# A change to a kernel

A Trainium2 kernel in raw Bass. Each change is traced through the code before it is run; then its result is given, and at the end why.

## The inputs

From the reference program:

~~~python
D_MODEL = 1024
BATCH = 1
SEQ = 128
DEPTH = 2
DEC_BATCH = 1
DEC_SEQ = 512
PAST_LEN = 128
GRID_W = 64
Q_BLOCK = 128
ROPE_THETA = 10000.0
DIFF_HEADS = 4
DIFF_HEAD_DIM = 64
DIFF_V_DIM = 2 * DIFF_HEAD_DIM
DIFF_QK_WIDTH = DIFF_HEADS * 2 * DIFF_HEAD_DIM
DIFF_WIDTH = DIFF_HEADS * DIFF_V_DIM
GQA_HEADS = 8
GQA_KV_HEADS = 2
GQA_HEAD_DIM = 64
GQA_GROUP = GQA_HEADS // GQA_KV_HEADS
GQA_WIDTH = GQA_HEADS * GQA_HEAD_DIM
GQA_KV_WIDTH = GQA_KV_HEADS * GQA_HEAD_DIM
FOURIER_GROUPS = 4
FOURIER_GROUP_DIM = 128
FOURIER_WIDTH = FOURIER_GROUPS * FOURIER_GROUP_DIM
N_BRANCH = 3
BRANCH_WIDTH = 512
IN_SIZES = (DIFF_QK_WIDTH, DIFF_QK_WIDTH, DIFF_WIDTH, GQA_WIDTH, GQA_KV_WIDTH, GQA_KV_WIDTH,
            FOURIER_WIDTH, N_BRANCH * D_MODEL)
IN_COLS = sum(IN_SIZES)
PEER_HEADS = 8
PEER_KEYS = 128
PEER_EXPERTS = PEER_KEYS * PEER_KEYS
PEER_QUERY_DIM = 128
PEER_HALF = PEER_QUERY_DIM // 2
PEER_TOPK = 16
PEER_CHUNK = 128
DEEPNORM_ALPHA = (2 * DEPTH) ** 0.25
def setup_inputs(seed: int = 0) -> dict:
    key = jax.random.key(seed)
    ks = jax.random.split(key, 24)
    def nrm(k, shape, scale):
        return jax.random.normal(k, shape, jnp.float32) * scale
    d = D_MODEL
    return {
        'x_prompt': nrm(ks[0], (BATCH, SEQ, d), 1.0),
        'x_sample': nrm(ks[1], (DEC_BATCH, DEC_SEQ, d), 1.0),
        'cache_diff_k': nrm(ks[2], (DEC_BATCH, DEPTH, PAST_LEN, DIFF_HEADS, 2 * DIFF_HEAD_DIM), 1.0),
        'cache_diff_v': nrm(ks[3], (DEC_BATCH, DEPTH, PAST_LEN, DIFF_HEADS, DIFF_V_DIM), 1.0),
        'cache_gqa_k': nrm(ks[4], (DEC_BATCH, DEPTH, PAST_LEN, GQA_KV_HEADS, GQA_HEAD_DIM), 1.0),
        'cache_gqa_v': nrm(ks[5], (DEC_BATCH, DEPTH, PAST_LEN, GQA_KV_HEADS, GQA_HEAD_DIM), 1.0),
        'c': nrm(ks[6], (DEC_BATCH, d), 1.0),
        'c_ctx': nrm(ks[7], (d,), 1.0),
        'w_mod': nrm(ks[8], (DEPTH, d, 6 * d), 0.5 * d ** -0.5),
        'b_mod': nrm(ks[9], (DEPTH, 6 * d), 0.01),
        'w_in': nrm(ks[10], (DEPTH, d, IN_COLS), d ** -0.5),
        'diff_lam': nrm(ks[11], (DEPTH, 4, DIFF_HEAD_DIM), 0.1),
        'diff_norm_g': 1.0 + nrm(ks[12], (DEPTH, DIFF_V_DIM), 0.01),
        'q_norm_g': 1.0 + nrm(ks[13], (DEPTH, GQA_HEAD_DIM), 0.01),
        'k_norm_g': 1.0 + nrm(ks[14], (DEPTH, GQA_HEAD_DIM), 0.01),
        'w_branch': nrm(ks[15], (DEPTH, N_BRANCH, BRANCH_WIDTH, d), DEEPNORM_BETA * BRANCH_WIDTH ** -0.5),
        'w_out': nrm(ks[16], (DEPTH, d, d), DEEPNORM_BETA * d ** -0.5),
        'ln_g': 1.0 + nrm(ks[17], (DEPTH, 2, d), 0.01),
        'ln_b': nrm(ks[18], (DEPTH, 2, d), 0.01),
        'peer_wq': nrm(ks[19], (DEPTH, d, PEER_HEADS * PEER_QUERY_DIM), d ** -0.5),
        'peer_subkeys': nrm(ks[20], (DEPTH, PEER_HEADS, 2, PEER_KEYS, PEER_HALF), PEER_HALF ** -0.5),
        'peer_u': nrm(ks[21], (DEPTH, PEER_EXPERTS, d), d ** -0.5),
        'peer_v': nrm(ks[22], (DEPTH, PEER_EXPERTS, d), DEEPNORM_BETA),
    }
def setup_inputs(seed=0):
    import zlib
    import numpy as np
    out = dict(_drawn_inputs(seed))
    spreads = {}
    factors = {'cache_diff_k': 7.599,
     'cache_diff_v': 7.265,
     'cache_gqa_k': 8.0,
     'cache_gqa_v': 8.0,
     'b_mod': 3.993,
     'diff_lam': 8.0,
     'diff_norm_g': 8.0,
     'q_norm_g': 8.0,
     'k_norm_g': 5.68}
    for name, (base, spread) in spreads.items():
        noise = np.random.default_rng([zlib.crc32(name.encode()), seed]).standard_normal(out[name].shape)
        drawn = base * np.exp(spread * noise) if base else spread * noise
        out[name] = __import__('jax').numpy.asarray(drawn.astype(out[name].dtype))
    for name, factor in factors.items():
        out[name] = (out[name] * factor).astype(out[name].dtype)
    return out
~~~

## The kernel

This version passes the check below. Parts that the changes do not touch are left out, as marked.

~~~python
from contextlib import ExitStack
import concourse.bass as bass
from concourse import mybir
from concourse.alu_op_type import AluOpType as ALU
F32 = mybir.dt.float32
F32R = mybir.dt.float32r
U32 = mybir.dt.uint32
ACT = mybir.ActivationFunctionType
AX = mybir.AxisListType
P = 128
D = 1024
KC = D // P
LAYERS = 2
NT = 5
T = NT * P
TH = T // 2
# ... lines 17 to 19 left out
ALPHA = float((2 * LAYERS) ** 0.25)
# ... lines 21 to 23 left out
RING = 4
SLOT = 2048
MOD1, GQ, KV, DQ, DK, DV, FZ, DFT, MOD2 = 0, 8, 10, 11, 13, 15, 17, 19, 21
MERGE, OUT, SUB, WQA, WQB, PEER = 37, 55, 59, 60, 64, 68
NB = KEYS // 2
PER_LAYER = PEER + 2 * NB
POSITION = [n % RING for n in range(WQA)] + [(n - WQA) % 3 for n in range(WQA, PEER)] \
    + [n % RING for n in range(PEER, PER_LAYER)]
FILLS = [POSITION.count(p) for p in range(RING)]
# ... lines 33 to 50 left out
NS = 2
ND = NT - NS
TD = ND * P
D0 = NS * P
QUADS = P // 4
N_QUAD = ND * QUADS
N_SPLIT = 2 * NB
PARAM_DMAS = 4
EXPERTS = KEYS * KEYS
PHASES = 2 * NS
GB = 8
# ... lines 62 to 67 stand in the diff
    return l * per_layer + n
def trunk(nc, weights, u_rows, v_rows, consts, x_in, cond, bcol, rows, lnrows, cache_k, cache_v, x_wait,
          y, new_dk, new_dv, new_gk, new_gv, gate_matrix):
    ctx = ExitStack()
    with ctx:
        def sem(name):
            return ctx.enter_context(nc.semaphore(name))
# ... lines 75 to 77 left out
        def at(name, shape, offset, dt=F32):
            size = 1
            for s in shape:
                size *= s
            assert offset + size <= slab_floats, (name, offset, size)
            t = nc.alloc_sbuf_tensor_at(name, [P] + list(shape), dt, offset=slab_at + 4 * offset)
            return t, offset + -(-size // 8) * 8
# ... lines 85 to 88 left out
        sidx, _ = at("sidx", [NS, P], row_at, U32)
        sgate, _ = at("sgate", [NS, P], row_at + NS * P)
        bc, o = at("bc", [48], o)
        modc, o = at("modc", [48, 2], o)
        cnd, o = at("cnd", [KC, 2], o)
        cnds, o = at("cnds", [KC, 2], o)
        stats, o = at("stats", [NT, 2, 6], o)
# ... lines 96 to 99 left out
        lamw, o = at("lamw", [16], o)
# ... lines 101 to 106 left out
        ring, o = at("ring", [RING, SLOT], o)
        ht_at = o
        hT, o = at("hT", [KC, T], o)
        x_at = o
        x, o = at("x", [NT, D], o)
        gate2, o = at("gate2", [2, D], o)
        arena = o
        ring_lo, _ = at("ring_lo", [RING, SLOT], ring_at, F32R)
        hT_lo, _ = at("hT_lo", [KC, T], ht_at, F32R)
        h_hi, _ = at("h_hi", [KC, T], x_at, F32R)
# ... lines 117 to 120 left out
        qT, o = at("qT", [8, T], o)
# ... lines 122 to 125 left out
        fT, o = at("fT", [4, T], o)
        ck_at = o
        ckb, _ = at("ckb", [640], ck_at)
        qcur, o = at("qcur", [8, P], ck_at)
        tmp_at = o
        lamp, _ = at("lamp", [2, 64], tmp_at + 4096)
        xn, _ = at("xn", [2, D], tmp_at)
        sq, _ = at("sq", [2560], tmp_at)
        rot, _ = at("rot", [4, 1024], tmp_at)
        in_hi = [at("in_hi0", [SLOT], f_at, F32R)[0],
                 at("in_hi1", [SLOT], tmp_at + 4224, F32R)[0]]
        acs, _ = at("acs", [2, 2, 512], tmp_at)
# ... lines 138 to 141 left out
        mhi, t = at("mhi", [2, SLOT], ck_at, F32R)
        assert t <= tmp_at + 3840
        sg, t = at("sg", [2, T], tmp_at + 3840 + 2 * D)
        mtmp, t = at("mtmp", [T], t)
        otmp, t = at("otmp", [2, 256], t)
        oall, _ = at("oall", [NT, D], z_at)
        mT, _ = at("mT", [KC, T], z_at)
        brT, _ = at("brT", [8, T], q_at)
        diag, t = at("diag", [2, 2, KC, P], k_at)
        x_mix, t = at("x_mix", [NT, D], k_at)
        lnr, t = at("lnr", [2, D], t)
        assert t <= f_at
        mT_lo, _ = at("mT_lo", [KC, T], z_at, F32R)
        mT_hi, _ = at("mT_hi", [KC, T], q_at, F32R)
        gate1, _ = at("gate1", [2, D], tmp_at + 3840)
        mrow, _ = at("mrow", [1024], slab_floats - 1024)
# ... lines 158 to 169 stand in the diff
        si, o = at("si", [16, TOPK], o, U32)
        sif, o = at("sif", [16, TOPK], o)
        pv, o = at("pv", [8, TOPK], o)
        pi, o = at("pi", [8, TOPK], o, U32)
        pii, o = at("pii", [2, P], o, U32)
        pif, o = at("pif", [2, P], o)
        idx, o = at("idx", [3, P], o)
# ... lines 177 to 200 stand in the diff
        ropes = const[:, C_ROPES:C_ROPES + P].rearrange("p (t f) -> p t f", t=4)
        PS = ctx.enter_context(nc.psum_tensor("PS", [P, 8 * 512], F32))
        def bank(b, a=0, e=512):
            return PS[:, b * 512 + a:b * 512 + e]
        def two_banks(b, n):
            return PS[:, b * 512:(b + 2) * 512].rearrange("p (b n) -> p b n", b=2)[:, :, 0:n]
        slot_full = [sem(f"slot_full{i}") for i in range(RING)]
        setup = sem("setup")
        ring_free = sem("ring_free")
# ... lines 210 to 274 left out
        idxT_full = sem("idxT_full")
        idxT_ready = sem("idxT_ready")
        eq_ready = sem("eq_ready")
        oh_ready = sem("oh_ready")
        quad_full = sem("quad_full")
# ... lines 280 to 285 stand in the diff
        split_ready = sem("split_ready")
        h_full = sem("h_full")
        gelu_ready = sem("gelu_ready")
        g_loaded = [sem(f"g_loaded{i}") for i in range(2)]
        weighed = sem("weighed")
# ... lines 291 to 296 left out
        got_full = [sem(f"got_full{i}") for i in range(GB)]
        got_used = sem("got_used")
# ... lines 299 to 304 left out
        def wait_slot(eng, l, n, extra=0):
            p = POSITION[n]
            eng.wait_ge(slot_full[p], 16 * (l * FILLS[p] + POSITION[:n].count(p) + 1 + extra))
# ... lines 308 to 311 left out
        for n in range(3):
            for half in range(2):
                done = 8 * n + 4 * half
# ... lines 315 to 319 left out
        assert len(last_use) == PEER
# ... lines 321 to 328 left out
        def _(sp):
            def load(l, n):
                sp.dma_start(ring[:, POSITION[n], :],
                             weights[bass.ds(l * PER_LAYER + n, 1)].rearrange("o p f -> (o p) f")
                             ).then_inc(slot_full[POSITION[n]], 16)
            with sp.Fori(0, LAYERS) as l:
                for n in range(PEER + RING):
                    if n < RING:
                        if n in (0, RING - 1):
                            sp.wait_ge(ring_free, l * 2 + (1 if n == 0 else 2))
                    else:
                        before = max(k for k in range(n) if POSITION[k] == POSITION[n])
                        s, per, value = last_use[before]
                        sp.wait_ge(s, layer_at(l, per, value))
                    load(l, n)
                def load_g(b, u):
# ... lines 345 to 355 stand in the diff
                        if u % 2 == 0:
                            sp.wait_ge(h_full, l * (2 * NB) + i * 4 + 2 * (b2 + 2))
                        else:
                            sp.wait_ge(v_full, l * NB + i * 2 + (b2 + 1))
                        sp.dma_start(ring[:, (RING + 1 + u) % RING, :],
                                     weights[bass.ds(l * PER_LAYER + i * 4 + (PEER + RING + 1 + u), 1)]
                                     .rearrange("o p f -> (o p) f")
                                     ).then_inc(slot_full[(RING + 1 + u) % RING], 16)
                        if u % 2 == 0:
                            sp.wait_ge(weighed, l * NB + i * 2 + (b2 + 1))
                            load_g(i * 2 + (2 + b2), b2)
                for s in range(2 * NB - 3, 2 * NB):
                    old = s - RING
                    if old % 2:
                        sp.wait_ge(h_full, layer_at(l, 2 * NB, 2 * ((old + 1) // 2 + 1)))
                    else:
                        sp.wait_ge(v_full, layer_at(l, NB, old // 2))
                    load(l, PEER + s)
                    if s < 2 * NB - 1:
                        b = s - (2 * NB - 3) + NB - 2
                        sp.wait_ge(weighed, layer_at(l, NB, b - 1))
                        load_g(b, b % 2)
            sp.wait_ge(layer_done, LAYERS)
            sp.dma_start(y.rearrange("t p d -> p t d"), x[:, :, :]).then_inc(y_stored, 16)
            sp.wait_ge(y_stored, 16)
        @block.gpsimd
        def _(pool):
# ... lines 383 to 385 left out
            for l in range(LAYERS):
# ... lines 387 to 394 left out
                for k in range(N_IN):
                    p = POSITION[GQ + k]
                    pool.wait_ge(in_hi_ready, layer_at(l, N_IN, k + 1))
                    nc.gpsimd.tensor_tensor(ring_lo[:, p, :], ring[:, p, :], in_hi[k % 2][:, :].bitcast(F32),
                                            ALU.subtract).then_inc(in_lo_ready, 1)
# ... lines 400 to 408 left out
                with pool.Fori(0, ND) as t:
                    def gate_quad(i, u):
                        pool.wait_ge(eq_ready, l * N_QUAD + t * QUADS + i * 4 + (u + 1))
                        g = idxT[:, 2, bass.ds(i * 16 + 4 * u, 4)].unsqueeze(2).broadcast_to([P, 4, P])
                        nc.gpsimd.tensor_tensor(ohB[:, u % 2, :, :], ohE[:, u % 2, :, :], g, ALU.mult).then_inc(oh_ready, 1)
                    for u in range(4):
                        if u >= 2:
                            pool.wait_ge(quad_full, l * N_QUAD + t * QUADS + (u - 1))
                        gate_quad(0, u)
                    with pool.Fori(1, P // 16) as i:
# ... lines 419 to 425 stand in the diff
                        pool.wait_ge(got_used, layer_at(l, N_GATHER, n - GB + 1))
                    pool.indirect_dma_start(
                        out=got[:, n % GB, :], out_offset=None,
                        in_=u_rows[:, :] if phase % 2 == 0 else v_rows[:, :],
                        in_offset=bass.IndirectOffsetOnAxis(ap=sidx[:, phase // 2, k:k + 1], axis=0),
                    ).then_inc(got_full[n % GB], 16)
                for phase in range(PHASES):
                    if phase % 2 == 0:
                        pool.wait_ge(sidx_ready, layer_at(l, NS, phase // 2 + 1))
                    for k in range(P):
                        gather(phase, k)
                pool.wait_ge(setup, 48)
                pool.wait_ge(v_full, layer_at(l, NB, NB))
                pool.dma_start(lnr2[:, :, :], lnrows[l * 2 + 1:l * 2 + 2].rearrange("o a n -> (o a n)")
# ... lines 440 to 442 left out
        def _(pe):
# ... lines 444 to 450 left out
            with pe.Fori(0, LAYERS) as l:
                def three(out, a_hi, a_lo, b_hi, b_lo, first, final):
                    mm(out, a_hi, b_hi, start=first, stop=False)
                    mm(out, a_hi, b_lo, start=False, stop=False)
                    return mm(out, a_lo, b_hi, start=False, stop=final)
                def modulation(slot, out, extra=0):
                    wait_slot(pe, l, slot, extra)
                    w = ring[:, slot % RING, :].rearrange("p (k n) -> p k n", k=KC)
                    group(out, [(cnds[:, c, :], w[:, c, :]) for c in range(KC)]).then_inc(mod_full, 1)
# ... lines 460 to 484 left out
                def project(k):
                    pe.wait_ge(in_lo_ready, layer_at(l, N_IN, k + 1))
                    w_hi = in_hi[k % 2][:, :].rearrange("p (k n) -> p k n", k=KC)
                    w_lo = ring_lo[:, POSITION[GQ + k], :].rearrange("p (k n) -> p k n", k=KC)
# ... lines 489 to 673 left out
                for k in range(4):
# ... lines 675 to 677 left out
                    for t in range(NT):
# ... lines 679 to 681 left out
                        for c in range(KC):
                            if j == 0:
                                pe.wait_ge(mT_lo_ready, layer_at(l, KC, c + 1))
                            last = three(bank(j % 4, 0, 256), mT_hi[:, c, t * P:t * P + P], mT_lo[:, c, t * P:t * P + P],
                                         w_hi[:, c, :], w_lo[:, c, :], c == 0, c == KC - 1)
# ... lines 687 to 689 left out
                keys = ring[:, POSITION[SUB], 0:1024].rearrange("p (h n) -> p h n", h=HEADS)
# ... lines 691 to 698 left out
                def query(j, cols, w, toks):
                    if j >= 4:
                        pe.wait_ge(q_ready, layer_at(l, N_Q, j - 3))
                    for n, c0 in enumerate(cols):
                        size = toks.stop - toks.start
                        last = group(bank(4 + j % 4, n * size, n * size + size),
                                     [(w[:, c, c0:c0 + P], hT[:, c, toks]) for c in range(KC)])
                    last.then_inc(q_full, 1)
                for k in range(4):
                    wait_slot(pe, l, WQA + k)
                    w = ring[:, POSITION[WQA + k], :].rearrange("p (c n) -> p c n", c=KC)
# ... lines 710 to 715 left out
                for k in range(4):
                    wait_slot(pe, l, WQB + k)
                    w = ring[:, POSITION[WQB + k], :].rearrange("p (c n) -> p c n", c=KC)
                    for hh in range(2):
                        query(4 + 2 * k + hh, (hh * P,), w, slice(P, T))
                pe.wait_ge(q_ready, layer_at(l, N_Q, N_Q))
                for t in range(NS):
                    for h in range(2):
                        for c in range(4):
                            last = turn(bank(4 + 2 * t + h, c * P, c * P + P), hT[:, 4 * h + c, t * P:t * P + P])
                        last.then_inc(htok_full, 1)
                pe.wait_ge(htok_ready, layer_at(l, 2 * NS, 2 * NS))
                for t in range(1, NS + 1):
                    score_tile(t)
                def expand_tile(t, final=False):
                    pe.wait_ge(idx_ready, l * ND + t + 1)
# ... lines 732 to 734 left out
                    if not final:
                        score_tile(t + (NS + 1))
                    with pe.Fori(0, P // 16) as i:
                        for u in range(4):
                            pe.wait_ge(oh_ready, l * N_QUAD + t * QUADS + i * 4 + (u + 1))
                            for k in range(4):
                                last = mm(bank(4 + u, k * P, k * P + P), ohA[:, u, k, :], ohB[:, u % 2, k, :],
                                          start=True, stop=True)
                            last.then_inc(quad_full, 1)
                with pe.Fori(0, ND - 1) as t:
                    expand_tile(t)
                expand_tile(ND - 1, final=True)
# ... lines 747 to 753 stand in the diff
                            pe.wait_ge(gelu_ready, l * (2 * NB) + b * 2 + (j - 1))
                        for c in range(KC):
                            last = three(bank(j, 0, TD), uh[:, c, j, :], ul[:, c, j, :],
# ... lines 757 to 763 stand in the diff
                        t, dh = n // 2, n % 2
                        for j in range(2):
                            last = three(bank(2 + n), W_hi[:, par, j, t * P:t * P + P],
                                         W_lo[:, par, j, t * P:t * P + P], vh[:, j, dh * 512:dh * 512 + 512],
                                         vl[:, j, dh * 512:dh * 512 + 512], first and j == 0, final and j == 1)
                    last.then_inc(v_full, 1)
                def split_wait(n):
                    pe.wait_ge(split_ready, l * N_SPLIT + n + 1)
                split_wait(0)
                up(0, PEER % RING, wait_gelu=False)
# ... lines 774 to 795 left out
                down(NB - 1, 3, 1, final=True)
        @block.scalar
        def _(act):
# ... lines 799 to 801 left out
            used = lamw[:, 11:12]
            nc.scalar.copy(used, const[:, 0:1]).then_inc(tile_expanded, 1)
            with act.Fori(0, LAYERS) as l:
# ... lines 805 to 807 left out
                def modulate(part, tiles):
                    for t in tiles:
                        s = 0 if t == 0 else 1
                        for h in range(2):
                            j = 10 * part + 2 * t + h
                            act.wait_ge(xT_full, layer_at(l, N_HT, j + 1))
                            for c in range(4):
                                k = 4 * h + c
                                q = 24 * part + k
                                last = A(hT[:, k, t * P:t * P + P], bank(4 + j % 4, c * P, c * P + P), ACT.Identity,
# ... lines 818 to 828 left out
                A(lamw[:, 2:4], lamw[:, 0:2], ACT.Exp).then_inc(lam_exp, 1)
                def in_slot_hi(k):
                    if k < N_IN:
                        wait_slot(act, l, GQ + k)
                        nc.scalar.copy(in_hi[k % 2][:, :], ring[:, POSITION[GQ + k], :]).then_inc(in_hi_ready, 1)
# ... lines 834 to 839 left out
                for t in range(NT):
                    nc.scalar.copy(h_hi[:, :, t * P:t * P + P], hT[:, :, t * P:t * P + P]).then_inc(h_hi_ready, 1)
# ... lines 842 to 891 left out
                def dft_out2(k):
# ... lines 893 to 896 left out
                    else:
                        nc.scalar.copy(fT[:, k - 1, P:T], src).then_inc(f2_ready, 1)
# ... lines 899 to 940 left out
                for w, dst in enumerate((gate1, gate2)):
# ... lines 942 to 945 left out
                act.dma_start(x_mix[:, :, :], x_wait[bass.ds(l, 1)].rearrange("o t p d -> p (o t) d")).then_inc(x_back, 16)
# ... lines 947 to 953 left out
                def slot_hi(g):
                    wait_slot(act, l, split_slot(g))
                    nc.scalar.copy(mhi[:, g % 2, :], ring[:, split_slot(g) % RING, :]).then_inc(mhi_ready, 1)
# ... lines 957 to 985 left out
                def query_tile(t):
                    cols = slice(t * P, t * P + P) if isinstance(t, int) else bass.ds(t * P, P)
                    nc.scalar.copy(qcur2[:, :, :], qT2[:, :, cols]).then_inc(qcur2_ready, 1)
                def copy_scores(t):
                    act.wait_ge(sc_full, l * NT + t + 1)
                    nc.scalar.copy(score[:, :, :].rearrange("p s n -> p (s n)"), PS[:, 0:2048]).then_inc(score_ready, 1)
                def pick_tile(t):
                    query_tile(t + 1)
# ... lines 994 to 999 stand in the diff
                    act.wait_ge(best_ready, l * NT + t + (NS + 1))
                    A(pw[:, :, :], pv[:, :, :], ACT.Exp).then_inc(exp_ready, 1)
                    act.wait_ge(idxT_full, l * ND + t + 1)
                    nc.scalar.copy(idxT[:, :, :].rearrange("p a n -> p (a n)"), bank(4, 0, 3 * P)).then_inc(idxT_ready, 1)
# ... lines 1004 to 1009 stand in the diff
                        with act.Fori(0, 4) as i:
                            for u in range(4):
                                act.wait_ge(quad_full, l * N_QUAD + t * QUADS + i * 4 + (16 * half + u + 1))
# ... lines 1013 to 1022 stand in the diff
                copy_scores(0)
                modulate(1, range(1, NT))
                for j in range(4, N_Q):
                    act.wait_ge(q_full, layer_at(l, N_Q, j + 1))
                    nc.scalar.copy(qT2[:, j - 4, P:T], bank(4 + j % 4)).then_inc(q_ready, 1)
                for t in range(NS):
                    for h in range(2):
                        act.wait_ge(htok_full, layer_at(l, 2 * NS, 2 * NS))
                        nc.scalar.copy(hT[:, 4 * h:4 * h + 4, t * P:t * P + P],
                                       bank(4 + 2 * t + h).rearrange("p (c n) -> p c n", c=4)).then_inc(htok_ready, 1)
                act.drain()
                for t in range(NS):
                    pick_tile(t)
                expand_tile(0, first=True)
# ... lines 1037 to 1048 stand in the diff
                        if buf_wait and j == 0:
                            act.wait_ge(weighed, l * NB + b)
                        A(act_g[:, j, :], bank(j, 0, TD), ACT.Gelu).then_inc(gelu_ready, 1)
                def weight_hi(b, par):
                    act.wait_ge(weighed, l * NB + b + 1)
# ... lines 1054 to 1056 left out
                def picked_gelu(s):
                    act.wait_ge(picked_ready, layer_at(l, NS, s + 1))
                    A(weight[:, :], picked[:, :], ACT.Gelu).then_inc(picked_act, 1)
                def block_of(i, u):
                    b = i * 2 + u
                    gelu(b)
# ... lines 1063 to 1072 stand in the diff
                block_of(0, 1)
                for phase in range(PHASES):
                    first, final = phase * TURNS, phase * TURNS + TURNS
                    with act.Fori(max(first, 1), min(final, NB // 2 - 1)) as i:
                        for u in range(2):
                            block_of(i, u)
                    if phase % 2 == 0:
                        picked_gelu(phase // 2)
                gelu(NB - 2)
                split_hi(3, NB // 2 - 1)
                weight_hi(NB - 2, 0)
                gelu(NB - 1)
# ... lines 1085 to 1087 left out
        def _(dve):
            tt, ts_, copy = nc.vector.tensor_tensor, nc.vector.tensor_scalar, nc.vector.tensor_copy
            stt = nc.vector.scalar_tensor_tensor
            reduce = nc.vector.tensor_reduce
            dve.wait_ge(setup, 48)
            for _ in range(2):
                nc.vector.memset(lamw[:, 10:11], 0.0).then_inc(ring_free, 1)
                dve.drain()
            copy(lamw[:, 8:10], const[:, 0:2]).then_inc(layer_free, 1)
            dve.drain()
            nc.vector.memset(lamw[:, 10:11], 0.0).then_inc(acc_taken, 1)
            with dve.Fori(0, LAYERS) as l:
                def root_wait(k):
                    dve.wait_ge(std_ready, layer_at(l, N_STD, k + 1))
                def statistics(src, tiles=range(NT)):
                    for t in tiles:
                        for h in range(2):
                            nc.vector.bn_stats(stats[:, t, h, :], src[:, t, 512 * h:512 * h + 512])
                    aggregate(tiles)
                def aggregate(tiles=range(NT)):
                    a, e = tiles[0], tiles[-1] + 1
                    dve.drain()
                    for t in tiles:
                        nc.vector.bn_aggr(mv[:, t, :], stats[:, t, :, :].rearrange("p a b -> p (a b)"))
                    dve.drain()
                    ts_(var[:, a:e], mv[:, a:e, 1], EPS, None, ALU.add).then_inc(var_ready, 1)
# ... lines 1114 to 1118 left out
                def h_low(t):
                    ts = slice(t * P, t * P + P)
                    dve.wait_ge(h_hi_ready, layer_at(l, NT, t + 1))
                    tt(hT_lo[:, :, ts], hT[:, :, ts], h_hi[:, :, ts].bitcast(F32), ALU.subtract).then_inc(h_lo_ready, 1)
                def normalise(t, dst):
                    return ts_(dst, x[:, t, :], mv[:, t, 0:1], rstd[:, t:t + 1], ALU.subtract, ALU.mult)
                def post_norm(src, rows_sb, tiles):
                    for t in tiles:
                        stt(x[:, t, :], src[:, t, :], mv[:, t, 0:1], rows_sb[:, 0, :], ALU.subtract, ALU.mult)
                    dve.drain()
                    for t in tiles:
                        last = stt(x[:, t, :], x[:, t, :], rstd[:, t:t + 1], rows_sb[:, 1, :], ALU.mult, ALU.add)
# ... lines 1131 to 1139 left out
                reduce(lamw[:, 0:2], lamp[:, :, :], AX.X, ALU.add).then_inc(lam_sum, 1)
# ... lines 1141 to 1150 left out
                stt(modc[:, 8:16, :], cols[:, 8:16, :], 1.0, bc[:, 8:16].unsqueeze(2).broadcast_to([P, 8, 2]),
                    ALU.add, ALU.add).then_inc(mod_ready, 1)
# ... lines 1153 to 1179 left out
                ts_(var[:, 0:50], var[:, 0:50], 1.0 / 64, EPS, ALU.mult, ALU.add).then_inc(var_ready, 1)
# ... lines 1181 to 1191 left out
                for buf, done in ((1, 25), (0, 35)):
                    dve.drain()
                    dve.wait_ge(z_ready, layer_at(l, N_Z, done))
                    rotary(z[:, buf, 1:NT, :].rearrange("p t (h d) -> p t h d", d=64), 8).then_inc(blk_ready, 1)
                dve.wait_ge(kv_stored, 64 * (l + 1))
                dve.wait_ge(f2_full, layer_at(l, N_F, N_F))
                def attend(t, nk):
# ... lines 1199 to 1202 left out
                    def maxima(u):
# ... lines 1204 to 1208 left out
                        ts_(nbias[:, u % 2, :], smx[:, u % 2, :], -SCALE, None, ALU.mult).then_inc(mx_ready, 1)
                    def weights_of(u):
# ... lines 1211 to 1223 left out
                        stt(wd[:, b, 0:w], prob[:, b, 0, 0:w], rinv[:, u % 4, 0:1], prob[:, b, 1, 0:w],
                            ALU.mult, ALU.add).then_inc(w_ready, 1)
# ... lines 1226 to 1256 left out
                ts_(modc[:, 32:40, :], modc[:, 32:40, :], 1.0, None, ALU.add).then_inc(mod_ready, 1)
# ... lines 1258 to 1263 left out
                ts_(var[:, 0:20], var[:, 0:20], 1.0 / P, EPS, ALU.mult, ALU.add).then_inc(var_ready, 1)
# ... lines 1265 to 1272 left out
                tt(dv4, dv4, row[:, 384:512].unsqueeze(1).unsqueeze(1).broadcast_to([P, NT, 4, P]),
                   ALU.mult).then_inc(dn_ready, 1)
                def slot_lo(g):
                    p = split_slot(g) % RING
                    dve.wait_ge(mhi_ready, layer_at(l, N_MSPLIT, g + 1))
                    tt(ring_lo[:, p, :], ring[:, p, :], mhi[:, g % 2, :].bitcast(F32), ALU.subtract).then_inc(mlo_ready, 1)
                def merged_lo(c):
                    dve.wait_ge(mT_hi_ready, layer_at(l, KC, c + 1))
                    tt(mT_lo[:, c, :], mT[:, c, :], mT_hi[:, c, :].bitcast(F32), ALU.subtract).then_inc(mT_lo_ready, 1)
                slot_lo(0)
                slot_lo(1)
                for j in range(N_MG):
# ... lines 1285 to 1290 left out
                    if n == 0:
                        tt(m, two_banks(b, TH), s, ALU.mult).then_inc(mg_done, 1)
                    else:
                        tt(tm, two_banks(b, TH), s, ALU.mult)
                        dve.drain()
                        tt(m, m, tm, ALU.add).then_inc(mg_done, 1)
# ... lines 1297 to 1304 left out
                for j in range(N_OUT):
# ... lines 1306 to 1311 left out
                    stt(x_mix[:, t, cols], x_mix[:, t, cols], ALPHA, otmp[:, j % 2, :], ALU.mult, ALU.add).then_inc(out_done, 1)
# ... lines 1313 to 1332 left out
                def pick(t, gates, expanded=None):
# ... lines 1334 to 1351 left out
                    tt(c4, sv[:, 0:8, :].unsqueeze(3).broadcast_to([P, 8, TOPK, TOPK]),
                       sv[:, 8:16, :].unsqueeze(2).broadcast_to([P, 8, TOPK, TOPK]), ALU.add)
# ... lines 1354 to 1370 left out
                    tt(pv[:, :, :], pv[:, :, :], pm[:, 8:16].unsqueeze(2).broadcast_to([P, 8, TOPK]),
                       ALU.subtract).then_inc(best_ready, 1)
# ... lines 1373 to 1379 left out
                    for p in range(2):
# ... lines 1381 to 1384 left out
                        tt(eq, eq, sif[:, 8 * p:8 * p + 8, :].unsqueeze(2).broadcast_to([P, 8, TOPK, TOPK]), ALU.mult)
                        dve.drain()
                        reduce(idx[:, p, :], cand[:, :, :].rearrange("p h (k m) -> p (h k) m", k=TOPK), AX.X, ALU.add)
                        dve.drain()
                    dve.wait_ge(exp_ready, l * NT + t + 1)
                    reduce(pm[:, 0:8], pw[:, :, :], AX.X, ALU.add)
# ... lines 1391 to 1393 left out
                    return tt(gates.rearrange("p (h k) -> p h k", h=8), pw[:, :, :],
                              pm[:, 8:16].unsqueeze(2).broadcast_to([P, 8, TOPK]), ALU.mult)
                for t in range(NS):
                    pick(t, sgate[:, t, :])
                    ts_(idx[:, 0, :], idx[:, 0, :], float(KEYS), const[:, bass.ds(l + C_BASE, 1)], ALU.mult, ALU.add)
                    dve.drain()
                    tt(sidx[:, t, :], idx[:, 0, :], idx[:, 1, :], ALU.add).then_inc(sidx_ready, 1)
                    dve.drain()
                with dve.Fori(0, ND) as t:
                    pick(t + NS, idx[:, 2, :], l * ND + t + 1).then_inc(idx_ready, 1)
                    dve.wait_ge(idxT_ready, l * ND + t + 1)
                    def onehots(i, u):
                        for n, oh in enumerate((ohA[:, u, :, :], ohE[:, u % 2, :, :])):
                            key = idxT[:, n, bass.ds(i * 16 + 4 * u, 4)].unsqueeze(2).broadcast_to([P, 4, P])
                            last = tt(oh, iota.unsqueeze(1).broadcast_to([P, 4, P]), key, ALU.is_equal)
                        last.then_inc(eq_ready, 1)
                    for u in range(4):
                        if u >= 2:
                            dve.wait_ge(oh_ready, l * N_QUAD + t * QUADS + (u - 1))
                        onehots(0, u)
                    with dve.Fori(1, P // 16) as i:
                        for u in range(4):
# ... lines 1416 to 1429 stand in the diff
                    dve.wait_ge(gelu_ready, l * (2 * NB) + b * 2 + 2)
                    tt(wtmp[:, :, :].rearrange("p j (g t) -> p j g t", t=64),
                       act_g[:, :, :].rearrange("p j (g t) -> p j g t", t=64),
                       G[:, u, :, :, :].rearrange("p g j t -> p j g t"), ALU.mult).then_inc(weighed, 1)
                def weight_lo(b, u):
                    dve.wait_ge(W_hi_ready, l * NB + b + 1)
                    tt(W_lo[:, u, :, :], wtmp[:, :, :], W_hi[:, u, :, :].bitcast(F32), ALU.subtract).then_inc(W_ready, 1)
# ... lines 1437 to 1455 stand in the diff
                        rows_of(phase, i, c)
                        rows_of(phase, i, c + 1)
                        weigh(b, u, i)
                        rows_of(phase, i, c + 2)
                        rows_of(phase, i, c + 3)
                        if not (final and u == 1):
                            split_lo((2 + 2 * u) % RING, i * 4 + (2 + 2 * u))
                        weight_lo(b, u)
                        rows_of(phase, i, c + 4)
                        rows_of(phase, i, c + 5)
                        if not (final and u == 1):
                            split_lo((3 + 2 * u) % RING, i * 4 + (3 + 2 * u))
                        rows_of(phase, i, c + 6)
                        rows_of(phase, i, c + 7)
                    if phase % 2 == 0:
# ... lines 1471 to 1476 stand in the diff
                    first, final = phase * TURNS, phase * TURNS + TURNS
                    with dve.Fori(first, min(final, NB // 2 - 1)) as i:
                        two_blocks(phase, i)
                    if phase == PHASES - 1:
                        two_blocks(phase, NB // 2 - 1, final=True)
                    if phase % 2 == 0:
# ... lines 1483 to 1500 stand in the diff
                last.then_inc(acc_taken, 1)
                dve.drain()
                for t in range(ND):
                    stt(x[:, NS + t, :], x[:, NS + t, :], ALPHA, mixed[:, t, :], ALU.mult, ALU.add)
                dve.drain()
                for t in range(NS, NT):
                    for h in range(2):
                        nc.vector.bn_stats(stats[:, t, h, :], x[:, t, 512 * h:512 * h + 512])
# ... lines 1509 to 1511 left out
                post_norm(x, lnr2, range(NT)).then_inc(layer_done, 1)
                dve.drain()
                copy(lamw[:, 8:10], const[:, 0:2]).then_inc(layer_free, 1)
def constants(np):
# ... lines 1516 to 1529 left out
    parts = [np.eye(P), np.tile(n, (P, 1)), cos, sin, -sin, rc, rs, np.ones((P, P)), np.tile(lam, (P, 1)),
             np.tile(base, (P, 1))]
    table = np.concatenate(parts, 1).astype(np.float32)
    assert table.shape[1] == NCONST
    m = np.arange(4 * P)
    ang = 2 * np.pi * ((m[:, None] * m[None, :]) % (4 * P)) / (4 * P)
    dft = [(g(ang) / np.sqrt(f(4 * P))).astype(np.float32).reshape(4, P, 4 * P).transpose(1, 0, 2).reshape(P, SLOT)
           for g in (np.cos, np.sin)]
    return table, dft
def weight_stream(np, w_mod, w_in, w_branch, w_out, peer_wq, peer_subkeys, peer_u, peer_v, dft):
    out = np.zeros((LAYERS, PER_LAYER, P, SLOT), np.float32)
    def columns(w, c0, width=256):
        return w[:, c0:c0 + width].reshape(-1, P, width).transpose(1, 0, 2).reshape(P, -1)
    for l in range(LAYERS):
# ... lines 1544 to 1550 left out
        for n in range(3):
            for half in range(2):
                slot = MERGE + 6 * n + 3 * half
                s[slot + 1] = columns(w_branch[l, n], 512 * half, 512)
                for g in range(2):
                    s[slot + 2 * g] = columns(w_in[l], 2816 + n * D + 512 * half + 256 * g)
# ... lines 1557 to 1560 left out
        u = peer_u[l].reshape(P, NB, 2, KC, P).transpose(1, 4, 3, 2, 0).reshape(NB, P, SLOT)
        v = peer_v[l].reshape(P, NB, 2, D).transpose(1, 0, 2, 3).reshape(NB, P, SLOT)
# ... lines 1563 to 1567 left out
def build(nc):
# ... lines 1569 to 1578 left out
    gate_matrix = dram("gate_matrix", (NB, P, 2 * TD), "Internal")
    x_wait = dram("x_wait", (LAYERS, NT, P, D), "Internal")
    trunk(nc, **ins, **outs, gate_matrix=gate_matrix, x_wait=x_wait)
# ... lines 1582 to 1614 left out
~~~

## The check

Each version is built for the chip and then run in the instruction-level simulator with its race detector on. The run must end, and the outputs must be finite and agree with the reference within bounds. A version can fail by a data race, a semaphore race, a deadlock, NaN or inf, wrong values, a read of memory that it has not written, or a refusal by the build. The simulator fills memory that was never written with NaN and refuses most reads of bytes that still belong to an earlier tile. The race detector takes semaphore waits and drains, with what follows from them, as order. Queue order serves between TensorE's matmuls and transposes, except in the row-tile case below; on another engine it does not order a compute instruction's write after an earlier compute instruction's read, whatever the distance. It also counts as data races, when nothing orders them, two engines on one PSUM bank and 32-partition quadrant, reads included; two matmuls from different row tiles of one tiling mode into one bank and quadrant; and two Pool instructions in which different Q7 cores both read or both write the same 16 partitions, the cores being counted from each operand's start partition. A wait on an engine's compute instruction covers its earlier compute instructions. Most reads of SBUF or PSUM bytes last written under another tensor's name are refused, padding included.

## Change 1, to the kernel above

~~~diff
--- before.py
+++ after.py
@@ -62,6 +62,7 @@
 PER_TURN = 16
 TURNS = P // PER_TURN
 N_GATHER = PHASES * P
+EARLY = 8
 C_ID, C_IOTA, C_COS, C_SIN, C_NSIN, C_ROPEC, C_ROPES, C_ONE, C_LAM, C_BASE = 0, 128, 256, 384, 512, 640, 768, 896, 1024, 1028
 NCONST = 1030
 def layer_at(l, per_layer, n):
@@ -158,12 +159,15 @@
         o = arena
         stg, o = at("stg", [2, NB, 2, 64], o)
         xn2, _ = at("xn2", [NT, D], arena)
+        q2_at = o
         qT2, o = at("qT2", [8, T], o)
+        oh_at = o
         ohA, _ = at("ohA", [4, 4, P], o)
         work, o = at("work", [16, P], o)
         ohE, _ = at("ohE", [2, 4, P], o)
         ohB, _ = at("ohB", [2, 4, P], o + 1024)
         cand, o = at("cand", [8, 256], o)
+        score_at = o
         score, o = at("score", [16, P], o)
         qcur2, _ = at("qcur2", [8, P], ring_at + POSITION[SUB] * SLOT + 1024)
         sv, o = at("sv", [16, TOPK], o)
@@ -177,24 +181,33 @@
         idxT, o = at("idxT", [3, P], o)
         pw, o = at("pw", [8, TOPK], o)
         pm, o = at("pm", [16], o)
-        o = arena
-        hi_at = o
-        ring_hi, o = at("ring_hi", [RING, SLOT], o, F32R)
-        hT_hi, o = at("hT_hi", [KC, TD], o, F32R)
+        half_at = [arena, arena + NB * P]
+        got_at = half_at[0]
+        got, o = at("got", [GB, D], got_at)
+        mixed, _ = at("mixed", [ND, D], got_at)
+        assert o <= half_at[1]
+        o = half_at[1]
+        ring_hi = [None] * RING
+        ring_hi[2], o = at("ring_hi2", [SLOT], o, F32R)
+        ring_hi[3], o = at("ring_hi3", [SLOT], o, F32R)
+        lnr2, _ = at("lnr2", [2, D], half_at[1])
+        acc, o = at("acc", [2, D], o)
+        spare, o = at("spare", [D], o)
+        assert o <= q2_at
+        hT_hi, o = at("hT_hi", [KC, TD], q2_at, F32R)
+        ring_hi[0], o = at("ring_hi0", [SLOT], o, F32R)
+        assert o <= oh_at
+        G, o = at("G", [2, 2 * ND, 2, 64], oh_at)
         W_hi, o = at("W_hi", [2, 2, TD], o, F32R)
+        act_g, o = at("act_g", [2, TD], o)
+        assert o <= score_at
+        ring_hi[1], o = at("ring_hi1", [SLOT], score_at, F32R)
         W_lo, o = at("W_lo", [2, 2, TD], o, F32R)
-        G, o = at("G", [2, 2 * ND, 2, 64], o)
-        act_g, o = at("act_g", [2, TD], o)
         wtmp, o = at("wtmp", [2, TD], o)
-        acc, o = at("acc", [NS, D], o)
-        got_at = o
-        got, o = at("got", [GB, D], o)
-        mixed, _ = at("mixed", [ND, D], got_at)
         picked, o = at("picked", [P], o)
         weight, o = at("weight", [P], o)
         pick16, o = at("pick16", [PER_TURN], o)
         weight16, o = at("weight16", [PER_TURN], o)
-        lnr2, _ = at("lnr2", [2, D], hi_at)
         ident = const[:, C_ID:C_ID + P]
         iota = const[:, C_IOTA:C_IOTA + P]
         ropec = const[:, C_ROPEC:C_ROPEC + P].rearrange("p (t f) -> p t f", t=4)
@@ -280,6 +293,7 @@
         quad_ready = sem("quad_ready")
         tile_expanded = sem("tile_expanded")
         g_stored = [sem(f"g_stored{i}") for i in range(2)]
+        g_early = sem("g_early")
         hhi_ready = sem("hhi_ready")
         hlo_ready = sem("hlo_ready")
         hi_ready = sem("hi_ready")
@@ -345,11 +359,13 @@
                     sp.dma_start(G[:, u, :, :, :].rearrange("p g j t -> p (g j t)"),
                                  gate_matrix[bass.ds(b, 1)].rearrange("o p n -> (o p) n")
                                  ).then_inc(g_loaded[u], 16)
-                sp.wait_ge(hhi_ready, l + 1)
+                sp.wait_ge(g_stored[0], layer_at(l, 16 * ND, 16 * ND))
+                sp.wait_ge(g_early, 16 * (l + 1))
                 load_g(0, 0)
                 load_g(1, 1)
                 sp.wait_ge(h_full, layer_at(l, 2 * NB, 2))
                 load(l, PEER + RING)
+                sp.wait_ge(g_stored[1], layer_at(l, 16 * ND, 16 * ND))
                 with sp.Fori(0, NB // 2 - 2) as i:
                     for u in range(4):
                         b2 = u // 2
@@ -419,7 +435,7 @@
                         for u in range(4):
                             pool.wait_ge(quad_full, l * N_QUAD + t * QUADS + i * 4 + (u - 1))
                             gate_quad(i, u)
-                pool.wait_ge(hhi_ready, l + 1)
+                pool.wait_ge(g_stored[0], layer_at(l, 16 * ND, 16 * ND))
                 def gather(phase, k):
                     n = phase * P + k
                     if n >= GB:
@@ -747,7 +763,7 @@
                 pe.wait_ge(quad_ready, layer_at(l, N_QUAD, N_QUAD))
                 pe.wait_ge(hlo_ready, l + 1)
                 def up(b, s, wait_gelu=True):
-                    uh = ring_hi[:, s, :].rearrange("p (c j n) -> p c j n", c=KC, j=2)
+                    uh = ring_hi[s][:, :].rearrange("p (c j n) -> p c j n", c=KC, j=2)
                     ul = ring_lo[:, s, :].rearrange("p (c j n) -> p c j n", c=KC, j=2)
                     for j in range(2):
                         if wait_gelu:
@@ -757,7 +773,7 @@
                                          hT_hi[:, c, :], hT_lo[:, c, D0:T], c == 0, c == KC - 1)
                         last.then_inc(h_full, 1)
                 def down(b, s, par, first=False, final=False):
-                    vh = ring_hi[:, s, :].rearrange("p (j n) -> p j n", j=2)
+                    vh = ring_hi[s][:, :].rearrange("p (j n) -> p j n", j=2)
                     vl = ring_lo[:, s, :].rearrange("p (j n) -> p j n", j=2)
                     pe.wait_ge(W_ready, l * NB + b + 1)
                     for n in range(2 * ND):
@@ -994,6 +1010,9 @@
                     act.wait_ge(best_ready, l * NT + t + 1)
                     A(pw[:, :, :], pv[:, :, :], ACT.Exp).then_inc(exp_ready, 1)
                     copy_scores(t + 1)
+                def split_hi(s, n):
+                    act.wait_ge(slot_full[s], 16 * (l * FILLS[s] + n + (POSITION[:PEER].count(s) + 1)))
+                    nc.scalar.copy(ring_hi[s][:, :], ring[:, s, :]).then_inc(hi_ready, 1)
                 def expand_tile(t, first=False, final=False):
                     if not final:
                         query_tile(t + (NS + 1))
@@ -1004,6 +1023,10 @@
                     if not final:
                         copy_scores(t + (NS + 1))
                     for half in range(2):
+                        if final and half == 1:
+                            nc.scalar.copy(hT_hi[:, :, :], hT[:, :, D0:T]).then_inc(hhi_ready, 1)
+                            split_hi(0, 0)
+                            split_hi(1, 0)
                         if not first:
                             act.wait_ge(g_stored[half], 16 * (l * ND + t))
                         st = stg[:, half, :, :, :].rearrange("p b j t -> p (b j) t")
@@ -1013,10 +1036,13 @@
                                 nc.scalar.copy(st[:, :, bass.ds(i * 16 + 4 * u, 4)],
                                                bank(4 + u).rearrange("p (t j) -> p j t", t=4)).then_inc(quad_ready, 1)
                         act.wait_ge(quad_ready, l * N_QUAD + t * QUADS + 16 * (half + 1))
-                        act.dma_start(
-                            gate_matrix.rearrange("b p (g n) -> p b g n", g=2 * ND)[:, :, bass.ds(t * 2 + half, 1), :]
-                            .rearrange("p b g n -> p b (g n)"),
-                            stg[:, half, :, :, :].rearrange("p b j t -> p b (j t)")).then_inc(g_stored[half], 16)
+                        parts = ((0, EARLY), (EARLY, NB)) if final and half == 1 else ((0, NB),)
+                        for b0, b1 in parts:
+                            act.dma_start(
+                                gate_matrix.rearrange("b p (g n) -> p b g n", g=2 * ND)[:, b0:b1, bass.ds(t * 2 + half, 1), :]
+                                .rearrange("p b g n -> p b (g n)"),
+                                stg[:, half, b0:b1, :, :].rearrange("p b j t -> p b (j t)")
+                                ).then_inc(g_early if b1 == EARLY else g_stored[half], 16)
                     nc.scalar.copy(used, const[:, 0:1]).then_inc(tile_expanded, 1)
                 wait_slot(act, l, SUB)
                 query_tile(0)
@@ -1037,12 +1063,7 @@
                 with act.Fori(1, ND - 1) as t:
                     expand_tile(t)
                 expand_tile(ND - 1, final=True)
-                for half in range(2):
-                    act.wait_ge(g_stored[half], layer_at(l, 16 * ND, 16 * ND))
-                nc.scalar.copy(hT_hi[:, :, :], hT[:, :, D0:T]).then_inc(hhi_ready, 1)
-                def split_hi(s, n):
-                    act.wait_ge(slot_full[s], 16 * (l * FILLS[s] + n + (POSITION[:PEER].count(s) + 1)))
-                    nc.scalar.copy(ring_hi[:, s, :], ring[:, s, :]).then_inc(hi_ready, 1)
+                act.wait_ge(quad_ready, layer_at(l, N_QUAD, N_QUAD))
                 def gelu(b, buf_wait=True):
                     for j in range(2):
                         act.wait_ge(h_full, l * (2 * NB) + b * 2 + (j + 1))
@@ -1063,10 +1084,10 @@
                     split_hi((3 + 2 * u) % RING, i + (3 + 2 * u) // RING)
                     weight_hi(b, u)
                     split_hi((4 + 2 * u) % RING, i + (4 + 2 * u) // RING)
-                split_hi(0, 0)
-                split_hi(1, 0)
+                gelu(0, False)
+                for half in range(2):
+                    act.wait_ge(g_stored[half], layer_at(l, 16 * ND, 16 * ND))
                 split_hi(2, 0)
-                gelu(0, False)
                 split_hi(3, 0)
                 weight_hi(0, 0)
                 split_hi(0, 1)
@@ -1416,14 +1437,13 @@
                             dve.wait_ge(quad_ready, l * N_QUAD + t * QUADS + i * 4 + (u - 3))
                             dve.wait_ge(oh_ready, l * N_QUAD + t * QUADS + i * 4 + (u - 1))
                             onehots(i, u)
-                dve.wait_ge(quad_ready, layer_at(l, N_QUAD, N_QUAD))
                 dve.wait_ge(hhi_ready, l + 1)
                 tt(hT_lo[:, :, D0:T], hT[:, :, D0:T], hT_hi[:, :, :].bitcast(F32), ALU.subtract).then_inc(hlo_ready, 1)
-                nc.vector.memset(acc[:, :, :], 0.0)
-                dve.drain()
                 def split_lo(s, n):
                     dve.wait_ge(hi_ready, l * N_SPLIT + n + 1)
-                    tt(ring_lo[:, s, :], ring[:, s, :], ring_hi[:, s, :].bitcast(F32), ALU.subtract).then_inc(split_ready, 1)
+                    tt(ring_lo[:, s, :], ring[:, s, :], ring_hi[s][:, :].bitcast(F32), ALU.subtract).then_inc(split_ready, 1)
+                sums = [acc[:, 0, :].rearrange("p (c n) -> p c n", c=KC), acc[:, 1, :].rearrange("p (c n) -> p c n", c=KC),
+                        spare[:, :].rearrange("p (c n) -> p c n", c=KC), hT[:, :, 0:P]]
                 def weigh(b, u, turn):
                     dve.drain()
                     dve.wait_ge(g_loaded[u], 16 * (l * (NB // 2) + turn + 1))
@@ -1437,19 +1457,18 @@
                 def rows_of(phase, turn, c):
                     s = phase // 2
                     dve.wait_ge(got_full[c % GB], 16 * (l * (N_GATHER // GB) + turn * (PER_TURN // GB) + (c // GB + 1)))
-                    buf = got[:, c % GB, :]
+                    b3 = got[:, c % GB, :].rearrange("p (c n) -> p c n", c=KC)
                     if phase % 2 == 0:
                         hs = hT[:, :, s * P:s * P + P]
-                        b3 = buf.rearrange("p (c n) -> p c n", c=KC)
                         stt(b3, b3, 1.0, hs, ALU.mult, ALU.mult,
                             accum_out=pick16[:, c:c + 1]).then_inc(got_used, 1)
                     else:
-                        stt(acc[:, s, :], buf, weight16[:, c:c + 1], acc[:, s, :], ALU.mult, ALU.add).then_inc(got_used, 1)
-                        dve.drain()
+                        if c in (0, 6, 14):
+                            dve.drain()
+                        stt(sums[c % 4], b3, weight16[:, c:c + 1], sums[c % 4], ALU.mult, ALU.add).then_inc(got_used, 1)
                 def two_blocks(phase, i, final=False):
                     if phase % 2:
                         copy(weight16[:, :], weight[:, bass.ds((i - phase * TURNS) * PER_TURN, PER_TURN)])
-                        dve.drain()
                     for u in range(2):
                         b = i * 2 + u
                         c = 8 * u
@@ -1471,6 +1490,18 @@
                         dve.drain()
                         copy(picked[:, bass.ds((i - phase * TURNS) * PER_TURN, PER_TURN)], pick16[:, :])
                     dve.drain()
+                def mix_row(t):
+                    tt(sums[0], sums[0], sums[1], ALU.add)
+                    tt(sums[2], sums[2], sums[3], ALU.add)
+                    dve.drain()
+                    tt(sums[0], sums[0], sums[2], ALU.add)
+                    dve.drain()
+                    tt(acc[:, 0, :], acc[:, 0, :], gate2[:, 0 if t == 0 else 1, :], ALU.mult)
+                    dve.drain()
+                    stt(x[:, t, :], x[:, t, :], ALPHA, acc[:, 0, :], ALU.mult, ALU.add)
+                    dve.drain()
+                    for h in range(2):
+                        nc.vector.bn_stats(stats[:, t, h, :], x[:, t, 512 * h:512 * h + 512])
                 for n in range(2):
                     split_lo(n, n)
                 for phase in range(PHASES):
@@ -1483,18 +1514,15 @@
                         copy(pick16[:, :], pick16[:, :]).then_inc(picked_ready, 1)
                         dve.wait_ge(picked_act, layer_at(l, NS, phase // 2 + 1))
                         tt(weight[:, :], weight[:, :], sgate[:, phase // 2, :], ALU.mult)
+                        for a in sums:
+                            nc.vector.memset(a, 0.0)
                         dve.drain()
+                    else:
+                        mix_row(phase // 2)
                 dve.wait_ge(v_full, layer_at(l, NB, NB - 1))
                 nc.vector.memset(lamw[:, 10:11], 0.0).then_inc(ring_free, 1)
-                for t in range(NS):
-                    tt(acc[:, t, :], acc[:, t, :], gate2[:, 0 if t == 0 else 1, :], ALU.mult)
-                    dve.drain()
-                    stt(x[:, t, :], x[:, t, :], ALPHA, acc[:, t, :], ALU.mult, ALU.add)
-                    dve.drain()
-                    for h in range(2):
-                        nc.vector.bn_stats(stats[:, t, h, :], x[:, t, 512 * h:512 * h + 512])
                 dve.wait_ge(v_full, layer_at(l, NB, NB))
-                nc.vector.memset(lamw[:, 10:11], 0.0).then_inc(ring_free, 1)
+                nc.vector.memset(lamw[:, 12:13], 0.0).then_inc(ring_free, 1)
                 for n in range(2 * ND):
                     t, dh = n // 2, n % 2
                     last = tt(mixed[:, t, 512 * dh:512 * dh + 512], bank(2 + n), gate2[:, 1, 512 * dh:512 * dh + 512], ALU.mult)
~~~

### Trace

1. The diff, hunk by hunk.
- `EARLY = 8`.
- `q2_at`, `oh_at` and `score_at` mark offsets.
- New layout: `got`/`mixed` on `stg` half 0; `ring_hi2`, `ring_hi3`, `lnr2`, `acc`, `spare` on half 1; `hT_hi`, `ring_hi0` on `qT2`; `G`, `W_hi`, `act_g` from `oh_at`; `ring_hi1`, `W_lo`, `wtmp`, `picked`, `weight` from `score_at`.
- New semaphore `g_early`.
- SP: `load_g(0,0)` waits on `g_stored[0]` and `g_early`; its loop waits on `g_stored[1]`.
- Pool: gathers wait on `g_stored[0]`.
- PE: `ring_hi[s]` indexing.
- ACT: the `hT_hi` copy, `split_hi(0,0)` and `split_hi(1,0)` move into the final tile before half 1; the last store is split in two; a `quad_ready` wait; `gelu(0)` goes before the `g_stored` waits.
- DVE: the `quad_ready` wait and `acc` memset go; four `sums`; drains only at c in (0, 6, 14); `mix_row`; memsets of `sums`; the second `ring_free` memset moves to `lamw[:, 12:13]`.

2. Offsets in floats from `arena`, taking KEYS = 128 and TOPK = 16 from the reference constants (NB = 64, ND = 3, TD = 384). `stg` is 2·64·2·64 = 16384, and half 1 starts at 64·128 = 8192. `got` is 8·1024 = 8192, so its assert holds exactly. Half 1 holds 2048+2048+2048+1024 = 7168, ending at 15360 ≤ 16384. `hT_hi` 3072 plus `ring_hi0` 2048 is 5120, equal to `qT2`, so `oh_at` = 21504. Routing side: `ohA`/`work` 21504–23552, `ohE` 23552–24576, `ohB` 24576–25600 (both on `cand`), `score_at` = 25600. Expert side: `G` 21504–23040, `W_hi` 23040–24576, `act_g` 24576–25344. `ring_hi1` takes 25600–27648, exactly `score`. After it `W_lo`, `wtmp` and the small tiles end at 27648+1536+768+288 = 30240, below the old expert layout's end (8192+3072+1536·3+768·2+2048+8192+288 = 27936)? It is above that, but the routing side runs to 27648+256·2+128·2+256·2+384·2+128+16 = 29840. The growth is 400 floats; `slab_floats` is left out, and `mrow` at the slab's last 1024 floats gives no total.

3. Is `qT2` dead when ACT writes `hT_hi` and `ring_hi0`? Its last printed read is `query_tile(4)` on ACT in tile t = 1. That copy raises `qcur2_ready`; the waits in `score_tile` are left out. ACT later waits `copy_scores(4)` on `sc_full`, and `idxT_full` for t = 2, which follows `idx_ready` and DVE's `pick`. If `score_tile` waits on `qcur2_ready`, the write is ordered through `sc_full`. That wait is not printed.

4. Is `score` dead when `split_hi(1,0)` writes `ring_hi1`? DVE's `pick(4)` ends with `.then_inc(idx_ready, 1)`, PE waits `idx_ready ≥ l·3+3`, and ACT waits `act.wait_ge(idxT_full, l*ND+t+1)`. A wait on a DVE instruction covers earlier DVE reads of `score`, so this closes. `split_hi(1,0)` needs slot 68+1 loaded; the `last_use` lines are left out, and `POSITION[SUB]` = 3 keeps slots 0 and 1 apart from the keys.

5. `load_g(0,0)` and `load_g(1,1)` write `G` over `ohA[0:3]`. SP waits `g_early ≥ 16(l+1)`. That DMA is issued after `act.wait_ge(quad_ready, … + 16*(half+1))` = 96 for l = 0. Each quad copy waited on `quad_full`, so all PE reads of `ohA` are complete. PE waited on `oh_ready`, and Pool on `eq_ready`, so the DVE writes are covered too. Blocks 0 and 1 of `gate_matrix` need g = 0..5. g = 0, 2, 4 are covered by `g_stored[0] ≥ 48`. g = 1 and 3 are covered by ACT's `g_stored[1] ≥ 16(l·3+2)` = 32 before the early DMA is issued, and g = 5 by `g_early`. Blocks from 2 on are loaded after `g_stored[1] ≥ 48`.

6. Semaphore counts. `g_stored[1]` still gains 16 per tile, since only the (8, 64) part raises it: 48 per layer. `g_early` gains 16 per layer, one DMA. `hi_ready` order stays 0, 1, 2, 3, matching `split_lo`'s n. `hi_ready` = 1, 2 now come earlier, with DVE's waits unchanged. No wait can be met by two different increments.

7. `got` over `stg` half 0. Pool waits `g_stored[0] ≥ 48`, the last store out of half 0. The gathers read `sidx`, unaffected. In the next layer ACT's first write of `stg` follows the layer chain through DVE, which consumed every `got` row before `layer_done`.

8. DVE without its `quad_ready` wait. `tt(hT_lo[:, :, D0:T], hT, hT_hi)` now runs while quads finish. PE's quad matmuls read `ohA` and `ohB` only, and its last reads of `hT` (queries, turns) are ordered through `q_full`/`htok_full` before `hhi_ready`. `split_lo(0,0)` writes `ring_lo[:,0]` after `hi_ready ≥ 1`. PE's `up` still waits `quad_ready ≥ 96`. `wtmp` lies at 29184–29952, over `idx`, `idxT` (29312–29696) and `pw`. Pool reads `idxT[:, 2]` until the last quad. `weigh` waits on `g_loaded`, which follows `g_early` and so `quad_ready` = 96, which closes it.

9. `act_g` over `ohB`: `gelu(0, False)` follows `act.wait_ge(quad_ready, …N_QUAD)`. `W_hi` over `ohE` and `ohA[3]` is written by `weight_hi(0,0)` later still. `ring_hi2/3` over half 1: `split_hi(2,0)` follows ACT's `g_stored[1] ≥ 48`, which covers blocks 8–63. Blocks 0–7 of half 1 are floats 8192–9216, inside `ring_hi2`, read by the early DMA. ACT has no `g_early` wait. Is there a chain? Before `split_hi(2,0)` ACT waits `h_full ≥ 2` (PE `up(0)`: `quad_ready`, `hlo_ready`, `split_ready`) and `g_stored[0]`, `g_stored[1]`. None follows `g_early`. Only SP waits on it, and SP's effects reach ACT through `slot_full[2]` only if that load is issued after the wait. `split_hi(2,0)` waits for slot PEER+2 = 70, loaded in `range(PEER + RING)`, before `sp.wait_ge(g_early, …)`. So that route is absent.

10. Does the later DMA's completion cover the earlier one on the same ACT queue? The Trainium skill's page "DMA: Bandwidth & Descriptors" states that completion is not FIFO per issuing engine in general, though each engine's semaphore write lands only after that engine's earlier writes. Both DMAs span 128 partitions and so would use all 16 engines, which makes the hardware order plausible. The check, however, takes only semaphore waits and drains as order, and no wait on `g_early` precedes ACT's write to floats 8192–10240. The early DMA's read of `stg[:, 1, 0:8]` and `nc.scalar.copy(ring_hi[2]…)` are unordered, in layer 0 already.

11. `sums`. `acc` and `spare` (12288–15360) lie over blocks 32–55 of half 1 and are first memset after `picked_act`, which follows ACT's `g_stored[1]` wait. `sums[3]` is `hT[:, :, 0:P]`, read in phase 0, with `dve.drain()` closing `two_blocks` before the memset; phase 2 reads `hT[:, :, P:2P]`. Reuse of `sums[c%4]`: drains occur at c = 0, in `weigh` after c = 1 and c = 9, at c = 6 and c = 14. Pairs (0,4), (1,5) have the `weigh` drain; (2,6), (3,7), (4,8), (5,9) have c = 6; (6,10) to (9,13) have the second `weigh`; (10,14), (11,15) have c = 14. `weight16` is covered by the c = 0 drain. `mix_row` drains between dependent steps and follows a drain. The two `ring_free` memsets now write different columns.

12. Weighing. Steps 5 to 8 and 11 close on printed lines; steps 2, 3 and 4 rest partly on lines left out. Step 10 leaves a missing order on every schedule, between the early store's read and `split_hi(2, 0)`. The forecast is a data race, unless the detector credits the later DMA's semaphore for the earlier DMA on the same queue.

Verdict before the run: it fails with a data race (chance of passing: 30 in 100).

### Result

The version passed the check.

## Why change 1 passed

A near version failed with a data race:

~~~text
RaceCondition: Single-core race (core 0)
READ(acc_133) without proper synchronization with prior op WRITE(acc_133) which is DVE instruction #1588, but this READ is only synchronized with DVE instructions through #1587.
[cut]
~~~

From that version to this one:

~~~diff
--- before.py
+++ after.py
@@ -1464,5 +1464,5 @@
                             accum_out=pick16[:, c:c + 1]).then_inc(got_used, 1)
                     else:
-                        if c in (0, 4, 12):
+                        if c in (0, 6, 14):
                             dve.drain()
                         stt(sums[c % 4], b3, weight16[:, c:c + 1], sums[c % 4], ALU.mult, ALU.add).then_inc(got_used, 1)
@@ -1523,5 +1523,5 @@
                 nc.vector.memset(lamw[:, 10:11], 0.0).then_inc(ring_free, 1)
                 dve.wait_ge(v_full, layer_at(l, NB, NB))
-                nc.vector.memset(lamw[:, 10:11], 0.0).then_inc(ring_free, 1)
+                nc.vector.memset(lamw[:, 12:13], 0.0).then_inc(ring_free, 1)
                 for n in range(2 * ND):
                     t, dh = n // 2, n % 2
~~~

The tightest place is the four-way accumulation in `rows_of`: `sums[c % 4]` is read and written again four rows later on DVE, and the race message shows that queue order does not cover such a read. The Trainium skill's page "VectorE: DVE Perf Modes" also warns against an unsynchronised same-engine read-after-write, though it measured one intervening instruction removing it, so here the checker is stricter than the chip measurement.

Drains stand at `if c in (0, 6, 14)` and at the head of `weigh`, after rows 1 and 9. Every pair (c, c+4) has one between: `weigh` covers (0,4), (1,5) and (6,10) to (9,13); c = 6 covers (2,6) to (5,9); c = 14 covers (10,14), (11,15). With the near version's `(0, 4, 12)`, rows 4 and 8, and rows 5 and 9, have no drain between them, since the second `weigh` follows row 9. Rows 4 and 8 use `sums[0]`, which is `acc[:, 0, :]`, and rows 5 and 9 use `sums[1]`, which is `acc[:, 1, :]`; no other pair lacks a drain. Row 4 is the first write after the drain at c = 4, which fits a write #1588 just past the synchronised #1587. The other changed line moves a memset to another column of `lamw`, a tensor that the message does not name.

The other exposed place is `split_hi(2, 0)`, which writes `ring_hi2` over `stg[:, 1, 0:8]`, read by the `g_early` store. ACT never waits on `g_early`; its last wait before the copy on a store is `act.wait_ge(g_stored[half], layer_at(l, 16 * ND, 16 * ND))`. The run reported no race there, so an order was accepted, likely this later store's completion; PE lines after `up(0, …)` are partly left out.

The trace in hindsight. Step 10 went wrong: "The check, however, takes only semaphore waits and drains as order, and no wait on `g_early` precedes ACT's write". It treated the `g_stored[1]` ≥ 48 wait as covering only blocks 8–63, after itself noting that both stores leave the ACT queue over 128 partitions and that each engine's semaphore write lands after that engine's earlier writes. Step 12 kept the same-queue credit as an exception and still forecast a race, with 30 in 100 for passing. Step 9's "None follows `g_early`" rests on the same reading of the `g_stored[1]` wait.

Step 2 counts the old expert layout's 27936 correctly but not the routing end: `sv`, `si` and `sif` are three tiles of 256 floats and it adds two, so the end is 30096 and the growth is 144 floats, not 400. Step 8 carries the slip: `idxT` lies at 29568–29952, and `wtmp` covers `idx` and `idxT` but not `pw`, over which `picked` lies; its order through `g_loaded` is unaffected. Step 11's drain pairs are right and close the risk that the near version shows.

To carry over. When a drain after every DVE accumulation is replaced by rotating accumulators, list each pair of rows that share an accumulator and find a drain between them, counting drains inside called helpers. When a store is split over two semaphores, test whether a wait on the later part orders the earlier one before forecasting a race.
